# Modulated linear-attention and delta-rule block followed by two attention layers

A Trainium2 kernel in Tile, and a series of changes to it. Each change is traced through the code, then its result is given.

`first_block` normalises and modulates token and context rows, runs the `gla` branch and the `gdn` branch, spills gate rows to DRAM and joins the branches in `merge`; `second_block` then calls `layer` twice. TensorE forms most products in one-bank PSUM tiles from `k.ps`, and the large projections split each fp32 operand into a high and a low part and sum three products. ScalarE, VectorE and GpSimd do the activations, elementwise work and splits, while DMAs issued from the sync and scalar queues bring in weights and tables. Tile derives the semaphore waits from tile accesses, and tiles of one tag share `bufs` slots, which they take at their first writes in code order.

## The kernel

This version passes the check below. Parts that the changes do not touch are left out, as marked.

~~~python
import math
from contextlib import ExitStack
from itertools import zip_longest
import numpy as np
import concourse.bass as bass
import concourse.tile as tile
from concourse import mybir
F32 = mybir.dt.float32
F32R = mybir.dt.float32r
I32 = mybir.dt.int32
AF = mybir.ActivationFunctionType
ALU = mybir.AluOpType
AX = mybir.AxisListType
PSUM = bass.MemoryType.PSUM
DRAM = bass.MemoryType.DRAM
P = 128
D = 1024
KT = D // P
T = 512
TC = 256
TA = T + TC
NT = T // P
NTC = TC // P
EPS = 1e-6
NEG = -1e30
# ... lines 26 to 37 left out
def const_tables_gla():
    c = {}
    s, t = np.arange(P)[:, None], np.arange(P)[None, :]
    c["diag2"] = 2.0 * np.eye(P)
    for m in (64, 32, 16, 8, 4, 2, 1):
        c[f"gl{m}"] = (s // (2 * m) == t // (2 * m)) & (s // m != t // m)
    return {k: np.ascontiguousarray(v, np.float32) for k, v in c.items()}
# ... lines 45 to 52 left out
def t5_bucket(d):
    d = np.maximum(d, 0)
    large = 16 + (np.log(np.maximum(d, 1).astype(np.float32) / np.float32(16))
                  / np.float32(math.log(512 / 16)) * np.float32(16)).astype(np.int32)
    return np.where(d < 16, d, np.minimum(large, 31))
# ... lines 58 to 80 left out
def packed(tables):
    at, n = {}, 0
    for name, v in tables.items():
        at[name] = (n, v.shape[1])
        n += v.shape[1]
    return at, n
TABLES = (const_tables(), *const_tables_2(), const_tables_gla(), const_tables_tri())
BANKS = {
# ... lines 89 to 94 left out
class K:
# ... lines 96 to 103 left out
    def pool(self, name, bufs=1, space=None, stack=None, side=None):
        kw = {} if space is None else {"space": space}
        if side:
            kw["side"] = side
        return (stack or self.ctx).enter_context(self.tc.tile_pool(name=name, bufs=bufs, **kw))
    def t(self, pool, shape, dt=F32, tag=None, bufs=None):
        self.n += 1
        kw = {} if bufs is None else {"bufs": bufs}
        return pool.tile(list(shape), dt, tag=tag or f"t{self.n}", name=f"{tag or 't'}_{self.n}", **kw)
    def one(self, stack, shape, dt=F32, side=None):
        self.n += 1
        return self.t(self.pool(f"p{self.n}", stack=stack, side=side), shape, dt)
    def ps(self, name="sm"):
        self.turn[name] = self.turn.get(name, -1) + 1
        tags = BANKS[name]
        tag = tags[self.turn[name] % len(tags)]
        return self.t(self.psum, [P, 512], F32, tag=tag, bufs=1 + (tag in "ABC"))
    def load_tables(self, which, stack=None, side=None, rows=P, t=None):
        at, n = packed(TABLES[which])
        if t is None:
            t = self.t(self.pool(f"tables{which}", stack=stack, side=side), [P, n], F32)
        self.nc.sync.dma_start(t[:rows], self.ins[f"const{which}"][:rows])
        self.tables.update({name: t[:, a:a + m] for name, (a, m) in at.items()})
    def const(self, name):
        return self.tables[name]
def mm(k, out, lhsT, rhs, start=True, stop=True, **kw):
    return k.nc.tensor.matmul(out, lhsT, rhs, start=start, stop=stop, **kw)
def tr(k, out, in_):
    return k.nc.tensor.transpose(out, in_, k.ident[:in_.shape[0], :in_.shape[0]])
def flat(ap):
    names = " ".join(f"d{i}" for i in range(len(ap.shape)))
    return ap.rearrange(f"{names} -> ({names})") if len(ap.shape) > 1 else ap
def bc(ap, shape):
    return ap.to_broadcast(shape)
def split(k, raw, hi, lo):
    k.nc.scalar.copy(hi, raw)
    k.flip += 1
    eng = k.nc.gpsimd if k.split_on[k.flip % len(k.split_on)] == "P" else k.nc.vector
    eng.tensor_tensor(lo, raw, hi.bitcast(F32), op=ALU.subtract)
class Weights:
    def __init__(self, k, src, pieces, kt=KT, width=P, home=None):
        w = src.rearrange("(kt p) n -> p kt n", p=P)
        self.per = max(1, 512 // width)
# ... lines 147 to 163 left out
    def __call__(self, kt, c0, n):
        return [x[:, kt % self.per, c0:c0 + n] for x in self.tiles[kt // self.per]]
def three(k, out, a, b, first, last):
    (ahi, alo), (bhi, blo) = a, b
    mm(k, out, ahi, bhi, start=first, stop=False)
    mm(k, out, ahi, blo, start=False, stop=False)
    mm(k, out, alo, bhi, start=False, stop=last)
def project(k, w, h, n=T, c0=0, tag="mm", step=None):
    ps = k.ps(tag)
    h = [x if isinstance(x, list) else [x[:, kt] for kt in range(x.shape[1])] for x in h]
    m = len(h[0])
    step = step or k.step
    for a in range(0, n, step):
        b = min(a + step, n)
        for kt in range(m):
            three(k, ps[:, a:b], w(kt, c0, P), [x[kt][:, a:b] for x in h], kt == 0, kt == m - 1)
    return ps[:, :n]
def by_tokens(k, w, h, tt, n, ps):
    for kt in range(KT):
        three(k, ps[:, :n], [x[:, kt, tt * P:tt * P + P] for x in h], w(kt, 0, n), kt == 0, kt == KT - 1)
    return ps[:, :n]
def power(k, out, x, scale, eps):
    nc = k.nc
    nc.vector.tensor_scalar(out, x, scale, eps, op0=ALU.mult, op1=ALU.add)
    nc.gpsimd.tensor_tensor(out, out, k.mhalf[:out.shape[0], :out.shape[1]], op=ALU.pow)
# ... lines 189 to 208 left out
def load_vectors(k, stack):
# ... lines 210 to 217 left out
    def columns(names, queue):
        total = sum(n for _, _, n in names)
        st = k.t(tmp, [P, P])
        out = k.t(pool, [P, total])
# ... lines 222 to 226 left out
        ps = k.ps("st")
        tr(k, ps[:, :total], st[:total])
        nc.vector.tensor_copy(out, ps[:, :total])
        return out
    nc.scalar.dma_start(k.ident, ins["ident"])
    k.vec["cc"] = columns(first, nc.scalar)
    yield
# ... lines 234 to 238 left out
def modulate(k, hx, hc, lhs, tab, tri, room):
    nc, ins = k.nc, k.ins
    V, A, G = nc.vector, nc.scalar, nc.gpsimd
    room = [r.rearrange("p a b c -> p (a b c)")[:, i:i + D] for r in room for i in range(0, r[0].size(), D)]
    with ExitStack() as es:
        vectors = load_vectors(k, es)
        next(vectors)
        pre = k.pool("pre", stack=es, side="right")
        xres = k.t(pre, [P, NT, D], F32)
        cres = k.t(pre, [P, NTC, D], F32)
        for dst, src, n in ((cres, ins["ctx"][0], NTC), (xres, ins["x"][0], NT)):
            for a in range(0, n, 2):
                nc.scalar.dma_start(dst[:, a:a + 2], src[a * P:(a + 2) * P].rearrange("(t p) d -> p t d", p=P))
        xT = k.t(pre, [P, KT, T], F32)
        cT = k.t(pre, [P, KT, TC], F32)
        sc = k.t(pre, [P, 16], F32)
        A.activation(sc, k.vec["cc"], AF.Tanh, scale=0.5)
        V.scalar_tensor_tensor(sc, sc, 1.0, k.vec["cc"], op0=ALU.add, op1=ALU.mult)
        wide = k.t(pre, [P, KT, 32], F32)
        G.memset(wide, 0.0)
        V.tensor_scalar(wide[:, :, 0:2], sc.rearrange("p (v kt) -> p kt v", v=2), 0.5, None, op0=ALU.mult)
        G.tensor_copy(lhs, wide[:, :, 0:2])
        next(vectors)
        mod = [(k.ps("mm")) for _ in range(2)]
        for j in range(2):
            for kt in range(0, KT, 2):
                for u in range(2):
                    w = room[(8 * j + kt + u) % len(room)].rearrange("p (a n) -> p a n", a=2)
                    c = u * D + 512 * j
                    nc.sync.dma_start(w, ins["w_mod"][0, kt * P:(kt + 2) * P, c:c + 512].rearrange("(a p) n -> p a n", p=P))
                    for a in range(2):
                        mm(k, mod[j][32 * u:32 * u + 32], wide[:, kt + a], w[:, a], kt + a == 0, kt + a == KT - 1)
        k.load_tables(4, t=tri)
        k.load_tables(0, t=tab)
        for src, n, dst in ((cres, NTC, cT), (xres, NT, xT)):
            for tt in range(n):
                r = rms_rows(k, pre, src[:, tt], D, "x")
                V.tensor_scalar(src[:, tt], src[:, tt], r, None, op0=ALU.mult)
            for kt in range(KT):
                ps = k.ps("st")
                for tt in range(n):
                    tr(k, ps[:, tt * P:(tt + 1) * P], src[:, tt, kt * P:(kt + 1) * P])
                (V.tensor_copy if kt % 2 else A.copy)(dst[:, kt], ps[:, :n * P])
        for j in range(2):
            modsb = k.t(pre, [64, 512], F32)
            V.tensor_copy(modsb, mod[j][:64])
            ps = k.ps("st")
            for b in range(4):
                tr(k, ps[:, b * 64:(b + 1) * 64], modsb[:, b * P:(b + 1) * P])
            half = ps[:, :256].rearrange("p (b u r) -> p u b r", b=4, u=2)
            bmod = k.vec["b_mod"][:, :16].rearrange("p (u b) -> p u b", u=2)[:, :, 4 * j:4 * j + 4]
            cols = k.t(pre, [P, 2, 2, 4], F32)
            for v in range(2):
                V.tensor_tensor(cols[:, v], half[:, :, :, v], bmod, op=ALU.add)
                V.scalar_tensor_tensor(cols[:, v, 1], cols[:, v, 1], 1.0, k.vec["norm_g"][:, 4 * j:4 * j + 4],
                                       op0=ALU.add, op1=ALU.mult)
            for v, src, (hi, lo) in ((1, cT, hc), (0, xT, hx)):
                for b in range(4):
                    kt = 4 * j + b
                    shift, scale = (cols[:, v, u, b:b + 1] for u in range(2))
                    A.activation(hi[:, kt], src[:, kt], AF.Identity, scale=scale, bias=shift)
                    V.tensor_scalar(src[:, kt], src[:, kt], scale, shift, op0=ALU.mult, op1=ALU.add)
                    (G if v or b == 3 else V).tensor_tensor(lo[:, kt], src[:, kt], hi[:, kt].bitcast(F32), op=ALU.subtract)
def silu2(k, out, x, tmp=None):
    tmp = out if tmp is None else tmp
    k.nc.scalar.activation(tmp, x, AF.Tanh, scale=0.5)
    k.nc.vector.scalar_tensor_tensor(out, tmp, 1.0, x, op0=ALU.add, op1=ALU.mult)
def first_block(k, es):
    spill = {n: k.t(k.dram, [m, P, T], F32) for n, m in (("ma", 8), ("bg", 4), ("mb", 8))}
    spill["gt"] = k.t(k.dram, [2, 512], F32)
    win = k.ins["w_in"][0]
    em = ExitStack()
    with ExitStack() as e0:
        rq = k.t(k.cpool, [P, NT, 4], F32)
        op = k.pool("o", stack=e0, side="right")
        with ExitStack() as e1:
            hx = [k.one(e1, [P, KT, T], F32R) for _ in range(2)]
            big = k.pool("fb", stack=e1)
            tab = k.t(big, [P, packed(TABLES[0])[1]])
# ... lines 318 to 320 left out
            with ExitStack() as e2:
                hc = [k.one(e2, [P, KT, TC], F32R) for _ in range(2)]
                tri = k.one(e2, [P, 3 * P])
                lhs = k.t(big, [P, KT, 2], F32)
                modulate(k, hx, hc, lhs, tab, tri, [s[n] for n in ("kn", "v", "kq")])
                with ExitStack() as e3:
                    bias_rows(k, e3)
                cp = k.pool("conv", stack=e2)
                with ExitStack() as e3:
                    k.load_tables(3, e3, side="right")
                    lp = k.pool("gla", stack=e3, side="right")
                    gates = small_block(k, big, lp, win, hx, hc)
                    gla(k, lp, win, hx, hc, gates, oa, 0)
                    convs(k, cp, win, hx, hc, 0, s)
                    gla(k, lp, win, hx, hc, gates, oa, 1)
                convs(k, cp, win, hx, hc, 1, s)
            gp = k.pool("gdnp", stack=e0, side="right")
            gc = k.pool("gdnc", stack=e1, side="right")
            fp = k.pool("fill", stack=e1)
            ya = [k.one(e1, [P, 4, T], F32R) for _ in range(2)]
            k.split_on = "VP"
            gla_out(k, fp, win, hx, oa, ya)
            ob = k.t(op, [P, NT, 4, P], F32, tag="o", bufs=1)
            Ls = [k.t(gp, [P, 4, 6, 64], F32, tag="L", bufs=2) for _ in range(2)]
            AT = [gdn_scores(k, gp, gates, pp, s, Ls) for pp in range(2)]
            TT = [gdn_inverses(k, gp, gc, gates, d, Ls[d]) for d in range(2)]
            gdn_chains(k, gp, gc, gates, s, TT, AT, ob)
            gdn_gates(k, fp, win, hx, spill)
            yb = gdn_gated(k, gp, gc, ob, rq, spill)
            fillers(k, fp, win, hx, lhs, ya, spill)
        k.h = [k.one(es, [P, KT, T], F32R) for _ in range(2)]
        x = k.t(k.pool("x", stack=es), [P, NT, D], F32)
        k.lpool = k.pool("layer", stack=es)
        k.nc.sync.dma_start(x, k.ins["x"][0].rearrange("(t p) d -> p t d", p=P))
        k.split_on = "V"
        finish = merge(k, em, yb, spill, x)
    finish()
    k.split_on = "PV"
    em.close()
    return x
def residual_gate(k, pool, lhs, spill):
    nc = k.nc
    ps = k.ps("mm")
    for kt in range(KT):
        for j in range(2):
            w = k.t(k.wpool, [P, 512], F32, tag="wraw", bufs=k.w_bufs)
            nc.sync.dma_start(w, k.ins["w_mod"][0, kt * P:(kt + 1) * P, 2 * D + 512 * j:2 * D + 512 * j + 512])
            mm(k, ps[32 * j:32 * j + 2], lhs[:, kt], w, kt == 0, kt == KT - 1)
    y, bias = (k.t(pool, [P, T], F32, tag="fill", bufs=2) for _ in range(2))
    for j in range(2):
        nc.sync.dma_start(bias[32 * j:32 * j + 1], k.ins["b_mod"][0:1, 2 * D + 512 * j:2 * D + 512 * j + 512])
        nc.vector.tensor_tensor(y[32 * j:32 * j + 1], ps[32 * j:32 * j + 1], bias[32 * j:32 * j + 1], op=ALU.add)
        nc.sync.dma_start(spill["gt"][j:j + 1], y[32 * j:32 * j + 1])
def gdn_gates(k, pool, win, hx, spill):
    nc = k.nc
    for b in range(4):
        y = k.t(pool, [P, T], F32, tag="fill", bufs=2)
        silu2(k, y, project(k, Weights(k, win, [(3104 + P * b, P, 0)]), hx, T, tag="fa"))
        nc.sync.dma_start(spill["bg"][b], y)
def fillers(k, pool, win, hx, lhs, ya, spill):
    nc = k.nc
    for b in range(16):
        if b == 12:
            residual_gate(k, pool, lhs, spill)
        y = k.t(pool, [P, T], F32, tag="fill", bufs=2)
        ps = project(k, Weights(k, win, [(3632 + P * b, P, 0)]), hx, T, tag="fb")
        nc.scalar.activation(y, ps, AF.Tanh, bias=k.bgate2[:, b:b + 1], scale=0.5)
        if b < 8:
            if b % 2 == 0:
                w = Weights(k, k.ins["w_gla_out"][0], [(P * b, 256, 0)], kt=4, width=256)
            ps = project(k, w, ya, T, b % 2 * P, tag="fc")
            nc.vector.scalar_tensor_tensor(y, y, 1.0, ps, op0=ALU.add, op1=ALU.mult)
            nc.sync.dma_start(spill["ma"][b], y)
        else:
            nc.sync.dma_start(spill["mb"][b - 8], y)
def rows_out(k, mT, src, home, done, after=None):
    w = Weights(k, src, [(0, 512, 0)], width=512)
    ps = [k.ps("ro") for _ in range(NT)]
    for tt in range(NT):
        by_tokens(k, w, mT, tt, 512, ps[tt])
    w = Weights(k, src, [(512, 512, 0)], width=512, home=[[x[:, None] for x in h] for h in home])
    for tt in range(NT):
        done(tt, 0, ps[tt])
# ... lines 404 to 411 left out
def gdn_gated(k, pool, small, ob, rq, spill):
    nc = k.nc
    V, A, G = nc.vector, nc.scalar, nc.gpsimd
    out = {}
    for half in (1, 0):
        hi = k.t(pool, [P, 1536], F32R, tag="L", bufs=2)[:, :D].rearrange("p (h n) -> p h n", h=4)
        lo = k.t(pool, [P, 4, 256], F32R, tag=("lt", "X")[half], bufs=1)
        ys = k.t(pool, [P, 6, 256], F32, tag=("TT", "row")[half], bufs=2 - half)[:, :4]
        nc.sync.dma_start(ys, spill["bg"][:, :, 256 * half:256 * half + 256].rearrange("h p n -> p h n"))
        for i in (2, 3) if half else (1, 0):
            ss, r2 = (k.t(small, [P, 4], F32, tag=tag, bufs=2) for tag in ("oss", "or2"))
            V.tensor_tensor(r2, rq[:, i], rq[:, i], op=ALU.mult)
            for h in range(4):
                junk = k.t(small, [P, 256], F32, tag="Y", bufs=2)[:, :P]
                A.activation(junk, ob[:, i, h], AF.Square, accum_out=ss[:, h:h + 1])
            V.tensor_tensor(ss, ss, r2, op=ALU.mult)
            power(k, ss, ss, 1.0 / P, EPS)
            V.tensor_tensor(ss, ss, rq[:, i], op=ALU.mult)
            V.tensor_tensor(ob[:, i], ob[:, i], bc(ss[:, :, None], [P, 4, P]), op=ALU.mult)
        for pp in range(2):
            heads = slice(2 * pp, 2 * pp + 2)
            ps = k.ps("mt")
            for n in range(4):
                tr(k, ps[:, n * P:(n + 1) * P], ob[:, 2 * half + n % 2, 2 * pp + n // 2])
            y4, p4 = (x.rearrange("p (n u j) -> p n u j", u=2, j=64)
                      for x in (ys[:, heads].rearrange("p h n -> p (h n)"), ps))
            for u in range(2):
                V.scalar_tensor_tensor(y4[:, :, u], p4[:, :, 1 - u], k.vec["gdn_onorm"][:, 0:1], y4[:, :, u],
                                       op0=ALU.mult, op1=ALU.mult)
            split(k, ys[:, heads], hi[:, heads], lo[:, heads])
        out[half] = hi, lo
    return out
def merge(k, es, yb, spill, x):
    nc, ins = k.nc, k.ins
    V, A, G = nc.vector, nc.scalar, nc.gpsimd
# ... lines 447 to 483 left out
def gla_out(k, pool, win, hx, oa, ya):
    nc = k.nc
    V, A, G = nc.vector, nc.scalar, nc.gpsimd
# ... lines 487 to 509 left out
def small_block(k, pool, lpool, win, hx, hc):
    nc, ins = k.nc, k.ins
    V, A, G = nc.vector, nc.scalar, nc.gpsimd
# ... lines 513 to 584 left out
def gla(k, pool, win, hx, hc, g, oa, b):
    nc, ins = k.nc, k.ins
    V, A, G = nc.vector, nc.scalar, nc.gpsimd
# ... lines 588 to 714 left out
def conv_block(k, pool, win, hx, hc, blk, y, out, bank):
    nc = k.nc
    V, A, G = nc.vector, nc.scalar, nc.gpsimd
    w = Weights(k, win, [(1568 + P * blk, P, 0)])
    if hc is not None:
        th = k.t(pool, [P, T], F32, tag="th", bufs=1)
        pad = k.t(pool, [P, TC + 2], F32, tag="cpad", bufs=1)
        G.memset(pad[:, 0:1], 0.0)
        G.memset(pad[:, TC + 1:TC + 2], 0.0)
        A.copy(pad[:, 1:TC + 1], project(k, w, hc, TC, tag=bank))
        acc = y[:, :X0]
        for j in (1, 0, 2):
            s = k.conv[:, 3 + j, blk:blk + 1]
            if j == 1:
                V.tensor_scalar(acc, pad[:, j:j + TC], s, None, op0=ALU.mult)
            else:
                V.scalar_tensor_tensor(acc, pad[:, j:j + TC], s, acc, op0=ALU.mult, op1=ALU.add)
        silu2(k, acc, acc, th[:, :X0])
    pad = k.t(pool, [P, 10, 66], F32, tag="xpad", bufs=2)
    G.memset(pad[:, 0:1], 0.0)
    G.memset(pad[:, 9:10], 0.0)
    G.memset(pad[:, 1:9, 0:1], 0.0)
    G.memset(pad[:, 1:9, 65:66], 0.0)
    ps = project(k, w, hx, T, tag=bank).rearrange("p (r c) -> p r c", c=64)
    A.copy(pad[:, 1:9, 1:65], ps)
    def tap(j):
        return pad[:, j // 3:j // 3 + 8, j % 3:j % 3 + 64], k.conv[:, j, blk:blk + 1]
    acc = y[:, -T:].rearrange("p (r c) -> p r c", c=64)
    part = k.t(pool, [P, T], F32, tag="th", bufs=1).rearrange("p (r c) -> p r c", c=64)
    A.activation(acc, ps, AF.Copy, scale=tap(4)[1])
    for n, j in enumerate((0, 1, 2)):
        src, c = tap(j)
        if n == 0:
            G.tensor_scalar(part, src, c, 0.0, op0=ALU.mult, op1=ALU.add)
        else:
            one = k.t(pool, [P, T], F32, tag="tap", bufs=1).rearrange("p (r c) -> p r c", c=64)
            if n == 1:
                A.activation(one, src, AF.Copy, scale=c)
            else:
                G.tensor_scalar(one, src, c, 0.0, op0=ALU.mult, op1=ALU.add)
            G.tensor_tensor(part, part, one, op=ALU.add)
    for j in (3, 5, 6, 7, 8):
        src, c = tap(j)
        V.scalar_tensor_tensor(acc, src, c, acc, op0=ALU.mult, op1=ALU.add)
    V.tensor_tensor(acc, acc, part, op=ALU.add)
    a, b = y[:, -T:], k.t(pool, [P, T], F32, tag="th", bufs=1)
    if out is not None:
        a, b = (z.rearrange("p (t i) -> p t i", i=P) for z in (a, b))
    silu2(k, a if out is None else out, a, b)
def by_tile(ap):
    return ap.rearrange("p (t a) (b j) -> p t (a b) j", a=2, b=2)
def convs(k, pool, win, hx, hc, pp, s):
    nc = k.nc
    V, A, G = nc.vector, nc.scalar, nc.gpsimd
    kn, v, kc, kq, rq = (s[n] for n in ("kn", "v", "kc", "kq", "rq"))
    for hd in (2 * pp, 2 * pp + 1):
        y = k.t(pool, [P, TA], F32, tag="y", bufs=2)
        conv_block(k, pool, win, hx, hc, 4 + hd, y, None, f"cm{pp}")
        rk = k.t(pool, [P, 6], F32, tag="rk", bufs=2)
        for a, n in ((0, 2), (2, 4)):
            ps = k.ps("tr")
            for t in range(n):
                tr(k, ps[:, t * P:(t + 1) * P], y[:, (a + t) * P:(a + t + 1) * P])
            for t in range(n):
                junk = k.t(pool, [P, NT, P], F32, tag="sq", bufs=1)[:, 0]
                A.activation(junk, ps[:, t * P:(t + 1) * P], AF.Square, accum_out=rk[:, a + t:a + t + 1])
            power(k, rk[:, a:a + n], rk[:, a:a + n], 1.0, 4 * EPS)
            V.tensor_tensor(kn[:, a:a + n, hd], ps[:, :n * P].rearrange("p (t d) -> p t d", d=P),
                            bc(rk[:, a:a + n, None], [P, n, P]), op=ALU.mult)
            ps = k.ps("tr")
            for t in range(n):
                tr(k, ps[:, t * P:(t + 1) * P], kn[:, a + t, hd])
            if a:
                A.copy(by_tile(kq[:, hd])[:, :, 0:4:3],
                       ps.rearrange("p (t u j) -> p t u j", u=2, j=64))
            else:
                A.copy(kc[:, hd], ps[:, :n * P])
    for hd in (2 * pp, 2 * pp + 1):
        y = k.t(pool, [P, TA], F32, tag="y", bufs=2)
        conv_block(k, pool, win, hx, hc, 8 + hd, y, None, f"cm{pp}")
        for a, n in ((0, 2), (2, 4)):
            ps = k.ps("tr")
            for t in range(n):
                tr(k, ps[:, t * P:(t + 1) * P], y[:, (a + t) * P:(a + t + 1) * P])
            A.activation(v[:, a:a + n, hd], ps[:, :n * P].rearrange("p (t d) -> p t d", d=P), AF.Copy, scale=0.5)
    for hd in (2 * pp, 2 * pp + 1):
        y = k.t(pool, [P, TA], F32, tag="y", bufs=2)
        q = by_tile(kq[:, hd])[:, :, 1:3].rearrange("p t u j -> p t (u j)")
        conv_block(k, pool, win, hx, None, hd, y[:, :T], q, f"cm{pp}")
        ps = k.ps("tr")
        sq = k.t(pool, [P, NT, P], F32, tag="sq", bufs=1)
        A.activation(sq, q, AF.Square)
        for t in range(NT):
            mm(k, ps[:, t:t + 1], sq[:, t], k.ones[:, 0:1])
        r = k.t(pool, [P, NT], F32, tag="rqh", bufs=2)
        power(k, r, ps[:, :NT], 1.0, 4 * EPS)
        for u in range(2):
            G.tensor_scalar(rq[64 - 64 * u:128 - 64 * u, :, hd], r[64 * u:64 * u + 64], 128.0 ** -0.5, 0.0,
                            op0=ALU.mult, op1=ALU.add)
def gdn_scores(k, pool, g, pp, s, Ls):
    nc = k.nc
    V, A, G = nc.vector, nc.scalar, nc.gpsimd
    kc, kq = s["kc"], s["kq"]
    def part(u):
        return slice(64 * u, 64 * u + 64)
    hv = "p (h t j) -> p h t j"
    rows = k.t(pool, [P, 2, 2, 6, 64], F32, tag="row", bufs=1)
    for d in range(2):
        for u in range(2):
            nc.sync.dma_start(rows[part(u), d].rearrange("p h t j -> p (h t j)"),
                              flat(g["rows"][u, 4 * d + 2 * pp:4 * d + 2 * pp + 2]).partition_broadcast(64))
    KK = k.t(pool, [P, 2, 6, 64], F32, tag="KK", bufs=1)
    KQ = k.t(pool, [P, 2, 4, 64], F32, tag="KQ", bufs=1)
    tag = "g" if pp == 0 else "tr"
    ps = k.ps(tag)
    pv = ps[:, :256].rearrange(hv, h=2, t=2)
    for h in range(2):
        for c in range(4):
            kk = kc[:, 2 * pp + h, 64 * c:64 * c + 64]
            mm(k, pv[part(c % 2), h, c // 2], kk, kk)
    A.copy(KK[:, :, :2], pv)
    for tp in range(2):
        ps = k.ps(tag)
        pv = ps.rearrange(hv, h=2, t=2)
        for h in range(2):
            for t in range(2):
                for u in range(2):
                    c = kq[:, 2 * pp + h, 4 * tp + 2 * t + u]
                    mm(k, pv[part(u), h, t], c[:, 64 * u:64 * u + 64], c)
        for u in range(2):
            A.copy(KK[part(u), :, 2 + 2 * tp:4 + 2 * tp], pv[part(u), :, :, 64 * u:64 * u + 64])
            V.tensor_copy(KQ[part(u), :, 2 * tp:2 * tp + 2], pv[part(u), :, :, 64 - 64 * u:128 - 64 * u])
    AT = k.t(pool, [P, 2, 2, 4, 64], F32, tag="AT", bufs=2)
    def each(name, d):
        return bc(g[name][:, :, 4 * d + 2 * pp:4 * d + 2 * pp + 2].rearrange("p t h -> p h t")[:, :, :, None],
                  [P, 2, 6, 64])
    for d in range(2):
        row = rows[:, d]
        V.tensor_tensor(row, row, each("gam", d), op=ALU.subtract)
        L = Ls[d][:, 2 * pp:2 * pp + 2]
        V.tensor_tensor(L.rearrange("p h t j -> p (h t) j"), row.rearrange("p h t j -> p (h t) j"),
                        bc(k.const("mx_" + "fb"[d])[:, None], [P, 12, 64]), op=ALU.max)
        A.activation(L, L, AF.Exp, scale=-1.0)
        G.tensor_tensor(L, L, each("beta", d), op=ALU.mult)
        V.tensor_tensor(L, L, KK, op=ALU.mult)
        V.tensor_tensor(AT[:, d], row[:, :, 2:], bc(k.const("mn_" + "fb"[d])[:, None, None], [P, 2, 4, 64]), op=ALU.min)
        A.activation(AT[:, d], AT[:, d], AF.Exp)
        G.tensor_tensor(AT[:, d], AT[:, d], KQ, op=ALU.mult)
    return AT
def gdn_inverses(k, pool, late, g, d, L):
    nc = k.nc
    V, A, G = nc.vector, nc.scalar, nc.gpsimd
    tags = ("g", "f") if d == 0 else ("tr", "g")
    at = [0]
    def ps_():
        at[0] += 1
        return k.ps(tags[at[0] % len(tags)])
    quarters = [slice(32 * q, 32 * q + 32) for q in range(4)]
    diag = k.t(late, [P, 32, 32], F32, tag="diag", bufs=1)
    G.memset(diag[:, 24:], 0.0)
    for q, ps in enumerate(quarters):
        A.copy(diag[ps, :24], L.rearrange("p h t j -> p (h t) j")[ps, :, 32 * (q % 2):32 * (q % 2) + 32])
    lt = k.t(pool, [P, 32, 32], F32, tag="lt", bufs=1)
    V.transpose(lt.rearrange("p i j -> p j i") if d == 0 else lt, diag.rearrange("p n j -> p j n"))
    X = k.t(pool, [P, 32, 32], F32, tag="X", bufs=1)
    o = k.t(late, [P, 256], F32, tag="Y", bufs=2)
    G.memset(X, 0.0)
    G.memset(X.rearrange("p i j -> p (i j)")[:, ::33], 1.0)
    for j in range(31):
        n = 31 - j
        p = o[:, :n * (j + 1)].rearrange("p (i j) -> p i j", j=j + 1)
        V.tensor_tensor(p, bc(lt[:, j + 1:, j:j + 1], [P, n, j + 1]), bc(X[:, j:j + 1, :j + 1], [P, n, j + 1]),
                        op=ALU.mult)
        V.tensor_tensor(X[:, j + 1:, :j + 1], X[:, j + 1:, :j + 1], p, op=ALU.subtract)
    turned = [k.t(pool, [P, 32, 32], F32, tag=tag, bufs=1) for tag in ("lt", "row")]
    for w in (1, 0):
        src = X if w == (1 - d) else X.rearrange("p i j -> p j i")
        V.transpose(turned[1 - w].rearrange("p n j -> p j n"), src)
    cmp = [turned[1 - w][:, :24] for w in range(2)]
    beta = g["beta"][:, :, 4 * d:4 * d + 4].rearrange("p t h -> p h t")
    bm = k.t(late, [P, 24, 2], F32, tag="bm", bufs=2)
    G.tensor_tensor(bm.rearrange("p (h t) b -> p h t b", h=4), bc(beta[:, :, :, None], [P, 4, 6, 2]),
                    bc(k.const("blk2")[:, None, None, :], [P, 4, 6, 2]), op=ALU.mult)
    TT = k.t(pool, [P, 4, 6, 64], F32, tag="TT", bufs=2)
    G.tensor_tensor(TT.rearrange("p h t (b j) -> p (h t) b j", b=2), bc(cmp[1][:, :, None, :], [P, 24, 2, 32]),
                    bc(bm[:, :, :, None], [P, 24, 2, 32]), op=ALU.mult)
    jb, ib = (0, 1) if d == 0 else (1, 0)
    rows_j, rows_i = ([quarters[2 * u + b] for u in range(2)] for b in (jb, ib))
    Ln = L.rearrange("p h t j -> p (h t) j")
    for pp in range(2):
        yps, d2 = (ps_()[:, :384].rearrange("p (n j) -> p n j", j=32) for _ in range(2))
        Y = k.t(late, [P, 12, 32], F32, tag="Yt", bufs=2)
        for n in range(12):
            for u in range(2):
                mm(k, yps[rows_j[u], n], Ln[rows_i[u], 12 * pp + n, 32 * jb:32 * jb + 32], cmp[1][rows_i[u], 12 * pp + n])
        for ps in rows_j:
            A.mul(Y[ps], yps[ps], -1.0)
        for n in range(12):
            for u in range(2):
                mm(k, d2[rows_j[u], n], cmp[0][rows_j[u], 12 * pp + n], Y[rows_j[u], n])
        heads = slice(2 * pp, 2 * pp + 2)
        for ps in rows_j:
            V.tensor_tensor(TT[ps, heads, :, 32 * ib:32 * ib + 32], d2[ps].rearrange("p (h t) j -> p h t j", h=2),
                            bc(beta[ps, heads, :, None], [32, 2, 6, 32]), op=ALU.mult)
    return TT
def gdn_chains(k, early, pool, g, s, TTs, ATs, ob):
    nc = k.nc
    V, A, G = nc.vector, nc.scalar, nc.gpsimd
# ... lines 923 to 929 left out
    def two(ps):
        return ps[:, :2 * P].rearrange("p (h e) -> p h e", h=2)
    def chunk(pp, step, d, name):
        TT, AT = TTs[d], ATs[pp]
# ... lines 934 to 942 left out
        if step > 0:
            S = state[pp, name]
# ... lines 945 to 1003 left out
def second_block(k, x, out):
    k.step = 512
    with ExitStack() as es:
# ... lines 1007 to 1012 left out
        for l in range(2):
            layer(k, pool, l, x, bias, sbias, out if l == 1 else None)
def bias_rows(k, es):
    nc, ins = k.nc, k.ins
    tp = k.pool("biast", stack=es)
# ... lines 1018 to 1048 left out
def vector_row(k, name, l):
    g = k.t(k.lpool, [P, D], F32, tag=name, bufs=1)
    k.nc.scalar.dma_start(g, k.ins[name][l].partition_broadcast(P))
    return g
# ... lines 1053 to 1067 left out
def layer(k, pool, l, x, bias, sbias, out):
    nc, ins = k.nc, k.ins
    V, A, G = nc.vector, nc.scalar, nc.gpsimd
# ... lines 1071 to 1100 left out
def rotated(k, pool, ps):
    V = k.nc.vector
# ... lines 1103 to 1108 left out
def compress(k, pool, l, kv):
    nc, ins = k.nc, k.ins
    V, A, G = nc.vector, nc.scalar, nc.gpsimd
# ... lines 1112 to 1156 left out
    return kc, vc
def gate_block(k, win, h, blk, mix):
    w = Weights(k, win, [(1708 + P * blk, P, 0)])
    silu2(k, mix[blk], project(k, w, h, tag="gb"))
def gated(k, blk, o, mix):
    k.nc.vector.tensor_tensor(mix[blk], mix[blk], o, op=ALU.mult)
def stacked(k, dst, ps, u, scale):
    a, b = (slice(64 * v, 64 * v + 64) for v in (u, 1 - u))
    k.nc.scalar.activation(dst[a], ps[a], AF.Copy, scale=scale)
    k.nc.vector.scalar_tensor_tensor(dst[b], ps[a], scale, dst[a].bitcast(F32), op0=ALU.mult, op1=ALU.subtract)
def doubled(k, hi, lo, ps, u):
    a, b = (slice(64 * v, 64 * v + 64) for v in (u, 1 - u))
    for c in (a, b):
        k.nc.scalar.copy(hi[c], ps[a])
    for c in (a, b):
        k.nc.vector.tensor_tensor(lo[c], ps[a], hi[a].bitcast(F32), op=ALU.subtract)
def scores(k, pool, pairs, mask, scale, first, acc, tag="s"):
    n = pairs[0][1].shape[1]
    ps = k.ps(tag)
    for j, (qT, kT) in enumerate(pairs):
        mm(k, ps[:, :n], qT, kT, j == 0, j == len(pairs) - 1)
    X = k.t(pool, [P, T], F32, tag="X", bufs=7)
    k.nc.vector.tensor_tensor_reduce(X[:, :n], ps[:, :n], mask, scale=-scale, scalar=first, op0=ALU.add,
                                     op1=ALU.min, accum_out=acc)
    return X[:, :n]
def soft(k, X, acc, total):
    k.nc.scalar.activation(X, X, AF.Exp, bias=acc, scale=-1.0, accum_out=total)
def turned(k, pool, X, norm, tag="ot"):
    k.nc.vector.tensor_scalar(X, X, norm, None, op0=ALU.mult)
    n = X.shape[1] // P
    ps = k.ps(tag)
    for j in range(n):
        tr(k, ps[:, j * P:(j + 1) * P], X[:, j * P:(j + 1) * P])
    pt = k.t(pool, [P, T], F32, tag="pt", bufs=4)
    k.nc.scalar.copy(pt[:, :n * P], ps[:, :n * P])
    return [pt[:, j * P:(j + 1) * P] for j in range(n)]
def products(k, o, qs, terms):
    for j in range(len(terms[0])):
        for u in range(2):
            v, p = terms[u][j]
            mm(k, o[64 * u:64 * u + 64, qs], v, p, j == 0, j == len(terms[u]) - 1)
def nsa(k, pool, l, win, h, bias, mix):
    nc, ins = k.nc, k.ins
    V, A, G = nc.vector, nc.scalar, nc.gpsimd
# ... lines 1201 to 1226 left out
    for b in range(2):
        gate_block(k, win, h, b, mix)
        o = k.ps("no")
        for i in range(NT):
# ... lines 1231 to 1235 left out
            for u in range(2):
# ... lines 1237 to 1241 left out
                X = k.cmp[i][:, 64 * u:64 * u + 64]
# ... lines 1243 to 1268 left out
def latent(k, pool, l, win, h, mix):
    nc, ins = k.nc, k.ins
    V, A, G = nc.vector, nc.scalar, nc.gpsimd
# ... lines 1272 to 1285 left out
    for u in range(3):
        ps = k.ps("ot")
        for tt in range(NT):
            tr(k, ps[:, tt * P:(tt + 1) * P], ckv[:, tt] if u == 2 else cq[:, tt, u * P:(u + 1) * P])
        g = k.vec["kv_norm"][:, l:l + 1] if u == 2 else k.vec["q_norm"][:, 2 * l + u:2 * l + u + 1]
        A.activation(cT[:, u], ps, AF.Copy, scale=g)
    wq = k.t(pool, [P, 2, 4, P], F32, tag="wq", bufs=1)
    src = ins["mla_w_uq_2"][l].rearrange("(kt p) (j c) -> p kt j c", p=P, j=4)
    for u in range(2):
        nc.sync.dma_start(wq[:, u, :, :96], src[:, u])
        nc.sync.dma_start(wq[:, u, :, 96:112], src[:, u, :, 80:96])
        nc.sync.dma_start(wq[:, u, :, 112:], src[:, u, :, 64:80])
    wkv = k.t(pool, [P, 512], F32, tag="wkv", bufs=1)
    nc.sync.dma_start(wkv, ins["mla_w_ukv_2"][l])
    ps = project(k, Weights(k, win, [(1580, 64, 0), (1036, 32, 64), (1052, 16, 96), (1036, 16, 112)]), h, tag="lk")
    k.ck = [k.t(pool, [P, T], F32R, tag=tag, bufs=1) for tag in ("ck", "cl")]
    doubled(k, *k.ck, ps, 0)
    kr = k.t(pool, [P, T], F32, tag="kr", bufs=1)
    V.tensor_copy(kr[64:96], rotated(k, pool, ps)[64:96])
    for b in range(2):
        o = k.ps("lo")
        kf = k.t(pool, [96, 2, T], F32, tag="kf", bufs=1)
        qf = k.t(pool, [96, 2, T], F32, tag="qf", bufs=1)
        for u in range(2):
            j = 2 * b + u
            ps = k.ps("lx")
            mm(k, ps, wkv[:, j * P:(j + 1) * P], cT[:, 2])
            A.copy(kf[:64, u], ps[:64])
            G.tensor_copy(kf[64:96, u], kr[64:96])
            ps = k.ps("lx")
            for kt in range(2):
                mm(k, ps, wq[:, kt, j], cT[:, kt], kt == 0, kt == 1)
            A.copy(qf[:64, u], ps[:64])
            G.tensor_copy(qf[64:96, u], rotated(k, pool, ps)[64:96])
        v = k.t(pool, [P, NT, 2, 64], F32, tag="vl", bufs=1)
        wv = wkv.rearrange("p (j u c) -> p j u c", j=4, u=2)[:, 2 * b:2 * b + 2, 1]
        ps = k.ps("ly")
        for tt in range(NT):
            mm(k, ps[:, tt * P:(tt + 1) * P], cT[:, 2, tt * P:(tt + 1) * P], wv)
        A.copy(v.rearrange("p t j c -> p (t j c)"), ps)
        gate_block(k, win, h, 2 + b, mix)
        for i in range(NT):
            qs = slice(i * P, (i + 1) * P)
            terms = []
            for u in range(2):
                mx = k.t(pool, [P, 1], F32, tag="mx", bufs=6)
                sm = k.t(pool, [P, 1], F32, tag="sum", bufs=6)
                X = scores(k, pool, [(qf[:, u, qs], kf[:, u, :(i + 1) * P])],
                           k.const("causal")[:, 384 - P * i:], 96.0 ** -0.5, 1e30, mx, "sl")
                soft(k, X, mx, sm)
                V.reciprocal(sm, sm)
                terms.append([(v[:, j, u], p) for j, p in enumerate(turned(k, pool, X, sm, "ol"))])
            products(k, o, qs, terms)
        gated(k, 2 + b, o, mix)
def sliding(k, pool, l, win, h, sbias, mix):
    nc, ins = k.nc, k.ins
    V, A, G = nc.vector, nc.scalar, nc.gpsimd
    sink = k.t(pool, [P, 2, 8], F32, tag="sink", bufs=1)
    nc.scalar.dma_start(sink[:, 0], ins["swa_sinks_2"][l].partition_broadcast(P))
    V.tensor_scalar(sink[:, 1], sink[:, 0], -1.0, None, op0=ALU.mult)
    for g in range(2):
        qs = [k.t(pool, [P, 2, T], F32R, tag=tag, bufs=1) for tag in ("sq", "kf")]
        for w in range(2):
            ps = project(k, Weights(k, win, [(1068 + P * (2 * g + w), P, 0)]), h, tag="sq")
            for u in range(2):
                stacked(k, qs[w][:, u], ps, u, 0.125)
            gate_block(k, win, h, 4 + 2 * g + w, mix)
        heads = slice(4 * g, 4 * g + 4)
        for i in range(NT):
            if i % 2 == 0:
                o = k.ps("oo").rearrange("p (w i n) -> p w i n", w=2, i=2)
            j0 = max(0, i - 1)
            nj = i + 1 - j0
            mx, sm, es = (k.t(pool, [P, 4], F32, tag=tag, bufs=bufs) for tag, bufs in (("mx", 6), ("sum", 6), ("es", 2)))
            Xs = []
            for w in range(2):
                for u in range(2):
                    n = 2 * w + u
                    ks = slice(j0 * P, (i + 1) * P)
                    t = slice(i * P, (i + 1) * P)
                    X = scores(k, pool, [(qs[w][:, u, t], k.ck[0][:, ks]), (qs[w][:, u, t], k.ck[1][:, ks])],
                               sbias[:, 4 * g + n, (P if i == 0 else 0):], 1.0, sink[:, 1, 4 * g + n:4 * g + n + 1],
                               mx[:, n:n + 1])
                    soft(k, X, mx[:, n:n + 1], sm[:, n:n + 1])
                    Xs.append(X)
            V.tensor_tensor(es, sink[:, 0, heads], mx, op=ALU.add)
            A.activation(es, es, AF.Exp)
            V.tensor_tensor(sm, sm, es, op=ALU.add)
            V.reciprocal(sm, sm)
            pt = []
            for u in range(2):
                ps = k.ps("ot")
                for w in range(2):
                    X, n = Xs[2 * w + u], 2 * w + u
                    V.tensor_scalar(X, X, sm[:, n:n + 1], None, op0=ALU.mult)
                    for j in range(nj):
                        tr(k, ps[:, (nj * w + j) * P:(nj * w + j + 1) * P], X[:, j * P:(j + 1) * P])
                p = k.t(pool, [P, T], F32, tag="pt", bufs=4)
                m = 2 * nj * P
                A.copy(p[:, :m], ps[:, :m])
                pt.append(p[:, :m].rearrange("p (w j n) -> p w j n", w=2, j=nj))
            for j in range(nj):
                for u in range(2):
                    mm(k, o[64 * u:64 * u + 64, :, i % 2], k.cv[:, j0 + j], pt[u][:, :, j], j == 0, j == nj - 1)
            if i % 2:
                for w in range(2):
                    z = mix[4 + 2 * g + w][:, (i - 1) * P:(i + 1) * P]
                    V.tensor_tensor(z, z, o[:, w].rearrange("p i n -> p (i n)"), op=ALU.mult)
_NAMES = ['x', 'c', 'ctx', 'c_ctx', 'w_mod', 'b_mod', 'norm_g', 'w_in', 'gla_up', 'gla_ub', 'gla_onorm',
          'gdn_conv', 'gdn_a_log', 'gdn_dt_bias', 'gdn_onorm', 'w_gla_out', 'w_gdn_out', 'b_gate', 'w_o',
          'final_g', 'w_in_2', 'w_out_2', 'norm_pre_2', 'norm_post_2', 'cmp_pos_2', 'cmp_w1_2', 'cmp_w2_2',
          'mla_q_norm_2', 'mla_w_uq_2', 'mla_kv_norm_2', 'mla_w_ukv_2', 'swa_sinks_2', 'rel_bias_2']
def extra_inputs():
    c = {f"const{i}": np.concatenate(list(t.values()), axis=1) for i, t in enumerate(TABLES)}
    return {"ident": np.eye(P, dtype=np.float32), **c}
def body(tc, ins, out):
    with ExitStack() as es:
        k = K(tc, ins, es)
        setup(k)
        x = first_block(k, es)
        second_block(k, x, out)
def kernel(**inputs):
# ... lines 1408 to 1412 left out
    ins = {n: nc.dram_tensor(n, a.shape, mybir.dt.from_np(a.dtype), kind="ExternalInput").ap()
           for n, a in arrays.items()}
    out = nc.dram_tensor("out", (1, T, D), F32, kind="ExternalOutput").ap()
# ... lines 1416 to 1420 left out
~~~

## The check

Each version is built for the chip and then run in the instruction-level simulator with its race detector on. The run must end, and the outputs must be finite and agree with the reference within bounds. A version can fail by a data race (a PSUM bank conflict among them), a semaphore race, a deadlock, NaN or inf, wrong values, a read of memory that it has not written, or a refusal by the build. The simulator fills memory that was never written with NaN and refuses most reads of bytes that still belong to an earlier tile. Tile gives a tile its slot at its first write; tiles of one tag take their slots in the order in which the code first writes them, while other ready work may be reordered; a deadlock over slots is found when the kernel is built.

## Change 1, to the kernel above

~~~diff
--- before.py
+++ after.py
@@ -267,7 +267,9 @@
                     c = u * D + 512 * j
                     nc.sync.dma_start(w, ins["w_mod"][0, kt * P:(kt + 2) * P, c:c + 512].rearrange("(a p) n -> p a n", p=P))
                     for a in range(2):
-                        mm(k, mod[j][32 * u:32 * u + 32], wide[:, kt + a], w[:, a], kt + a == 0, kt + a == KT - 1)
+                        q = 64 * a + 32 * u
+                        mm(k, mod[j][q:q + 32], wide[:, kt + a], w[:, a], kt == 0, kt == KT - 2,
+                           tile_position=(0, q))
         k.load_tables(4, t=tri)
         k.load_tables(0, t=tab)
         for src, n, dst in ((cres, NTC, cT), (xres, NT, xT)):
@@ -280,11 +282,14 @@
                     tr(k, ps[:, tt * P:(tt + 1) * P], src[:, tt, kt * P:(kt + 1) * P])
                 (V.tensor_copy if kt % 2 else A.copy)(dst[:, kt], ps[:, :n * P])
         for j in range(2):
-            modsb = k.t(pre, [64, 512], F32)
-            V.tensor_copy(modsb, mod[j][:64])
+            modsb = k.t(pre, [P, 512], F32)
+            V.tensor_copy(modsb, mod[j])
             ps = k.ps("st")
             for b in range(4):
-                tr(k, ps[:, b * 64:(b + 1) * 64], modsb[:, b * P:(b + 1) * P])
+                for a in range(2):
+                    part = slice(64 * a, 64 * a + 64)
+                    mm(k, ps[:, b * 64:(b + 1) * 64], modsb[part, b * P:(b + 1) * P], k.ident[part, part],
+                       a == 0, a == 1)
             half = ps[:, :256].rearrange("p (b u r) -> p u b r", b=4, u=2)
             bmod = k.vec["b_mod"][:, :16].rearrange("p (u b) -> p u b", u=2)[:, :, 4 * j:4 * j + 4]
             cols = k.t(pre, [P, 2, 2, 4], F32)
~~~

The change accumulates even and odd `kt` of the modulation in separate 32-partition strips of `mod[j]`, and adds the halves with matmuls against blocks of `k.ident` instead of transposes. Two things are to be checked: whether the four groups in each `mod[j]` bank accumulate independently under their start flags, and whether the paired matmuls over `part` leave both halves' sum where `half` reads it.

`q = 64 * a + 32 * u` takes the values 0, 32, 64 and 96, and each matmul writes 32 partitions, one quadrant. `kt` runs 0, 2, 4, 6, so each strip gets four matmuls, with its start at `kt == 0` and its stop at `kt == KT - 2`. A start clears the bits of the bank only in the quadrants it writes. All contract 128 rows, so they are column tiles of one row tile, and the four groups are independent.

In the join, `modsb[part, ...]` has 64 rows, starting at partition 0 for `a` = 0 and at 64 for `a` = 1. Against the identity block each gives a transposed half, and `a == 0` then `a == 1` would add them in the columns that `half` reads. But these are two row tiles, and both write the same 64 fp32 columns of `ps` on all 128 partitions. The Trainium skill, page "PSUM — Partial Sum Buffer", says that different row tiles may not access one bank at once and that software must order them. The loop issues the two back to back on TensorE with no wait between, so their writes race.

Verdict: it fails with a data race.

Result: the version failed with a data race.

~~~text
PsumBankConflict: PSUM bank conflict (core 0): PE WRITE(B_79_334) and the earlier PE WRITE(B_79_334) both use PSUM bank 2, partitions 0-31, and nothing orders them: the earlier instruction is PE instruction #64 and engine PE is only synchronized with PE instructions through #46. PSUM collision: two Tensor Engine matmuls from different row tiles (stationary operands at SBUF partitions 0 and 64, tiling mode 64x128) write the same PSUM bank quadrant (partitions 0-127 and 0-127) without ordering. The PE array runs different row tiles of one tiling mode concurrently; on trn2 this is NRT error 1004 (PSUM_COLLISION) at 4 or more fp32 columns per matmul and silently wrong sums at 1-2 columns. Order the two with a semaphore wait, or put them on different banks. (neuron-cc's scheduler fences such pairs, in a pass concourse does not run; Tile serializes the accesses to each PSUM bank.)
[cut]
~~~

## Change 2, to the kernel above

~~~diff
--- before.py
+++ after.py
@@ -267,7 +267,9 @@
                     c = u * D + 512 * j
                     nc.sync.dma_start(w, ins["w_mod"][0, kt * P:(kt + 2) * P, c:c + 512].rearrange("(a p) n -> p a n", p=P))
                     for a in range(2):
-                        mm(k, mod[j][32 * u:32 * u + 32], wide[:, kt + a], w[:, a], kt + a == 0, kt + a == KT - 1)
+                        q = 64 * a + 32 * u
+                        mm(k, mod[j][q:q + 32], wide[:, kt + a], w[:, a], kt == 0, kt == KT - 2,
+                           tile_position=(0, q))
         k.load_tables(4, t=tri)
         k.load_tables(0, t=tab)
         for src, n, dst in ((cres, NTC, cT), (xres, NT, xT)):
@@ -279,12 +281,17 @@
                 for tt in range(n):
                     tr(k, ps[:, tt * P:(tt + 1) * P], src[:, tt, kt * P:(kt + 1) * P])
                 (V.tensor_copy if kt % 2 else A.copy)(dst[:, kt], ps[:, :n * P])
+        both = k.t(pre, [P, 64], F32)
+        V.tensor_tensor(both, k.ident[:, :64], k.ident[:, 64:], op=ALU.add)
         for j in range(2):
-            modsb = k.t(pre, [64, 512], F32)
-            V.tensor_copy(modsb, mod[j][:64])
+            modsb = k.t(pre, [P, 512], F32)
+            V.tensor_copy(modsb, mod[j])
             ps = k.ps("st")
             for b in range(4):
-                tr(k, ps[:, b * 64:(b + 1) * 64], modsb[:, b * P:(b + 1) * P])
+                for a in range(2):
+                    part = slice(64 * a, 64 * a + 64)
+                    mm(k, ps[:, b * 64:(b + 1) * 64], modsb[part, b * P:(b + 1) * P], k.ident[part, part],
+                       a == 0, a == 1)
             half = ps[:, :256].rearrange("p (b u r) -> p u b r", b=4, u=2)
             bmod = k.vec["b_mod"][:, :16].rearrange("p (u b) -> p u b", u=2)[:, :, 4 * j:4 * j + 4]
             cols = k.t(pre, [P, 2, 2, 4], F32)
~~~

The change splits the modulation sums over four 32-partition strips of `mod[j]`, joins them by matmuls against `k.ident`, and writes a new tile `both` that nothing reads. Two things are to be checked: whether pool `pre` has room for `both` and the build accepts it without a reader, and whether the matmuls over `part` sum the right strips into `ps`.

`both` is `[P, 64]` of fp32, 256 bytes per partition, with a default tag and so a slot of its own. Its one access is the `V.tensor_tensor` that adds two halves of `k.ident`, both starting at partition 0. `modsb` grows to 128 rows but still takes 2048 bytes per partition. So `pre` grows by 256 bytes beside the 48 KiB of `xres`, `cres`, `xT` and `cT`, and an unread tile breaks no rule of the check.

Rows 0 to 63 of `modsb` hold the sums over even `kt`, rows 64 to 127 those over odd `kt`. Each `mm` over `part` contracts 64 rows with a 64 × 64 identity block, and the second adds to the first, so the strips are the right ones. The operands start at partitions 0 and 64, however, which puts the matmuls on different row tiles. Both target `ps[:, b * 64:(b + 1) * 64]`: one bank, every quadrant, 64 columns. By the Trainium skill, page "PSUM — Partial Sum Buffer", such a pair collides at four or more fp32 columns unless software orders it. No line does, which is a data race.

Verdict: it fails with a data race.

Result: the version failed with a data race.

~~~text
PsumBankConflict: PSUM bank conflict (core 0): PE WRITE(B_80_336) and the earlier PE WRITE(B_80_336) both use PSUM bank 2, partitions 0-31, and nothing orders them: the earlier instruction is PE instruction #64 and engine PE is only synchronized with PE instructions through #46. PSUM collision: two Tensor Engine matmuls from different row tiles (stationary operands at SBUF partitions 0 and 64, tiling mode 64x128) write the same PSUM bank quadrant (partitions 0-127 and 0-127) without ordering. The PE array runs different row tiles of one tiling mode concurrently; on trn2 this is NRT error 1004 (PSUM_COLLISION) at 4 or more fp32 columns per matmul and silently wrong sums at 1-2 columns. Order the two with a semaphore wait, or put them on different banks. (neuron-cc's scheduler fences such pairs, in a pass concourse does not run; Tile serializes the accesses to each PSUM bank.)
[cut]
~~~

## Change 3, to the kernel above

~~~diff
--- before.py
+++ after.py
@@ -345,9 +345,10 @@
             AT = [gdn_scores(k, gp, gates, pp, s, Ls) for pp in range(2)]
             TT = [gdn_inverses(k, gp, gc, gates, d, Ls[d]) for d in range(2)]
             gdn_chains(k, gp, gc, gates, s, TT, AT, ob)
+            acc = k.t(gc, [P, 2, T], F32, tag="diag", bufs=1)
             gdn_gates(k, fp, win, hx, spill)
             yb = gdn_gated(k, gp, gc, ob, rq, spill)
-            fillers(k, fp, win, hx, lhs, ya, spill)
+            fillers(k, fp, win, hx, lhs, acc, ya, spill)
         k.h = [k.one(es, [P, KT, T], F32R) for _ in range(2)]
         x = k.t(k.pool("x", stack=es), [P, NT, D], F32)
         k.lpool = k.pool("layer", stack=es)
@@ -358,30 +359,37 @@
     k.split_on = "PV"
     em.close()
     return x
-def residual_gate(k, pool, lhs, spill):
+def residual_gate(k, acc, pool, lhs, spill):
     nc = k.nc
-    ps = k.ps("mm")
+    V = nc.vector
     for kt in range(KT):
         for j in range(2):
             w = k.t(k.wpool, [P, 512], F32, tag="wraw", bufs=k.w_bufs)
             nc.sync.dma_start(w, k.ins["w_mod"][0, kt * P:(kt + 1) * P, 2 * D + 512 * j:2 * D + 512 * j + 512])
-            mm(k, ps[32 * j:32 * j + 2], lhs[:, kt], w, kt == 0, kt == KT - 1)
+            c = lhs[:, kt, 0:1]
+            if kt == 0:
+                V.tensor_scalar(acc[:, j], w, c, None, op0=ALU.mult)
+            else:
+                V.scalar_tensor_tensor(acc[:, j], w, c, acc[:, j], op0=ALU.mult, op1=ALU.add)
+    ps = k.ps("mm")
     y, bias = (k.t(pool, [P, T], F32, tag="fill", bufs=2) for _ in range(2))
     for j in range(2):
-        nc.sync.dma_start(bias[32 * j:32 * j + 1], k.ins["b_mod"][0:1, 2 * D + 512 * j:2 * D + 512 * j + 512])
-        nc.vector.tensor_tensor(y[32 * j:32 * j + 1], ps[32 * j:32 * j + 1], bias[32 * j:32 * j + 1], op=ALU.add)
-        nc.sync.dma_start(spill["gt"][j:j + 1], y[32 * j:32 * j + 1])
+        one = slice(32 * j, 32 * j + 1)
+        mm(k, ps[one], k.ones[:, 0:1], acc[:, j])
+        nc.sync.dma_start(bias[one], k.ins["b_mod"][0:1, 2 * D + 512 * j:2 * D + 512 * j + 512])
+        V.tensor_tensor(y[one], ps[one], bias[one], op=ALU.add)
+        nc.sync.dma_start(spill["gt"][j:j + 1], y[one])
 def gdn_gates(k, pool, win, hx, spill):
     nc = k.nc
     for b in range(4):
         y = k.t(pool, [P, T], F32, tag="fill", bufs=2)
         silu2(k, y, project(k, Weights(k, win, [(3104 + P * b, P, 0)]), hx, T, tag="fa"))
         nc.sync.dma_start(spill["bg"][b], y)
-def fillers(k, pool, win, hx, lhs, ya, spill):
+def fillers(k, pool, win, hx, lhs, acc, ya, spill):
     nc = k.nc
     for b in range(16):
         if b == 12:
-            residual_gate(k, pool, lhs, spill)
+            residual_gate(k, acc, pool, lhs, spill)
         y = k.t(pool, [P, T], F32, tag="fill", bufs=2)
         ps = project(k, Weights(k, win, [(3632 + P * b, P, 0)]), hx, T, tag="fb")
         nc.scalar.activation(y, ps, AF.Tanh, bias=k.bgate2[:, b:b + 1], scale=0.5)
@@ -776,7 +784,7 @@
             for t in range(n):
                 tr(k, ps[:, t * P:(t + 1) * P], y[:, (a + t) * P:(a + t + 1) * P])
             for t in range(n):
-                junk = k.t(pool, [P, NT, P], F32, tag="sq", bufs=1)[:, 0]
+                junk = k.t(pool, [P, P], F32, tag="sq", bufs=1)
                 A.activation(junk, ps[:, t * P:(t + 1) * P], AF.Square, accum_out=rk[:, a + t:a + t + 1])
             power(k, rk[:, a:a + n], rk[:, a:a + n], 1.0, 4 * EPS)
             V.tensor_tensor(kn[:, a:a + n, hd], ps[:, :n * P].rearrange("p (t d) -> p t d", d=P),
@@ -802,10 +810,10 @@
         q = by_tile(kq[:, hd])[:, :, 1:3].rearrange("p t u j -> p t (u j)")
         conv_block(k, pool, win, hx, None, hd, y[:, :T], q, f"cm{pp}")
         ps = k.ps("tr")
-        sq = k.t(pool, [P, NT, P], F32, tag="sq", bufs=1)
-        A.activation(sq, q, AF.Square)
         for t in range(NT):
-            mm(k, ps[:, t:t + 1], sq[:, t], k.ones[:, 0:1])
+            sq = k.t(pool, [P, P], F32, tag="sq", bufs=1)
+            A.activation(sq, q[:, t], AF.Square)
+            mm(k, ps[:, t:t + 1], sq, k.ones[:, 0:1])
         r = k.t(pool, [P, NT], F32, tag="rqh", bufs=2)
         power(k, r, ps[:, :NT], 1.0, 4 * EPS)
         for u in range(2):
~~~

The change forms the residual gate's products on VectorE in `acc`, sums partitions with one matmul per half, and shrinks the `"sq"` tiles of `convs` to one token tile. Two things are to be checked: whether the `"diag"` slot in `gc` is free and large enough when `acc` is first written, and whether each `"sq"` tile is consumed before the next takes its slot.

`acc` is `[P, 2, T]` of fp32: 2 × 512 × 4 = 4096 bytes per partition. `diag` in `gdn_inverses` is `[P, 32, 32]`, also 4096 bytes, in the tag's one slot. The `diag` of each `d` is read last by the `V.transpose` that fills the first `lt`, which needs nothing from `residual_gate`. `acc` is first written there at `kt == 0`, behind both in code order, so the slot comes free for it and fits. `gc` belongs to `e1`, which is still open around `fillers`. Each `w` is released by the VectorE instruction that reads it. The two matmuls on `k.ones` write partitions 0 and 32, different quadrants, so neither start disturbs the other's row.

In `convs` the `"sq"` tiles are all `[P, P]`, 512 bytes, with one slot. A `junk` tile has no reader and is released after its `A.activation`. Each `sq` is read by one `mm` into column `t` of `ps`; the next square waits for that matmul, which needs no later tile. A start clears bits but not data, so the four one-column sums survive until `power` reads them.

Verdict: it passes the check.

Result: the version passed the check.

## Change 4, to the kernel above

~~~diff
--- before.py
+++ after.py
@@ -1343,54 +1343,34 @@
     sink = k.t(pool, [P, 2, 8], F32, tag="sink", bufs=1)
     nc.scalar.dma_start(sink[:, 0], ins["swa_sinks_2"][l].partition_broadcast(P))
     V.tensor_scalar(sink[:, 1], sink[:, 0], -1.0, None, op0=ALU.mult)
-    for g in range(2):
-        qs = [k.t(pool, [P, 2, T], F32R, tag=tag, bufs=1) for tag in ("sq", "kf")]
-        for w in range(2):
-            ps = project(k, Weights(k, win, [(1068 + P * (2 * g + w), P, 0)]), h, tag="sq")
+    for b in range(4):
+        o = k.ps("oo")
+        q = k.t(pool, [P, 2, T], F32R, tag="sq", bufs=1)
+        ps = project(k, Weights(k, win, [(1068 + P * b, P, 0)]), h, tag="sq")
+        for u in range(2):
+            stacked(k, q[:, u], ps, u, 0.125)
+        gate_block(k, win, h, 4 + b, mix)
+        for i in range(NT):
+            qs = slice(i * P, (i + 1) * P)
+            j0 = max(0, i - 1)
+            mx = k.t(pool, [P, 2], F32, tag="mx", bufs=6)
+            sm = k.t(pool, [P, 2], F32, tag="sum", bufs=6)
+            es = k.t(pool, [P, 2], F32, tag="es", bufs=2)
+            Xs = []
             for u in range(2):
-                stacked(k, qs[w][:, u], ps, u, 0.125)
-            gate_block(k, win, h, 4 + 2 * g + w, mix)
-        heads = slice(4 * g, 4 * g + 4)
-        for i in range(NT):
-            if i % 2 == 0:
-                o = k.ps("oo").rearrange("p (w i n) -> p w i n", w=2, i=2)
-            j0 = max(0, i - 1)
-            nj = i + 1 - j0
-            mx, sm, es = (k.t(pool, [P, 4], F32, tag=tag, bufs=bufs) for tag, bufs in (("mx", 6), ("sum", 6), ("es", 2)))
-            Xs = []
-            for w in range(2):
-                for u in range(2):
-                    n = 2 * w + u
-                    ks = slice(j0 * P, (i + 1) * P)
-                    t = slice(i * P, (i + 1) * P)
-                    X = scores(k, pool, [(qs[w][:, u, t], k.ck[0][:, ks]), (qs[w][:, u, t], k.ck[1][:, ks])],
-                               sbias[:, 4 * g + n, (P if i == 0 else 0):], 1.0, sink[:, 1, 4 * g + n:4 * g + n + 1],
-                               mx[:, n:n + 1])
-                    soft(k, X, mx[:, n:n + 1], sm[:, n:n + 1])
-                    Xs.append(X)
-            V.tensor_tensor(es, sink[:, 0, heads], mx, op=ALU.add)
+                hd = 2 * b + u
+                ks = slice(j0 * P, (i + 1) * P)
+                X = scores(k, pool, [(q[:, u, qs], k.ck[0][:, ks]), (q[:, u, qs], k.ck[1][:, ks])],
+                           sbias[:, hd, (P if i == 0 else 0):], 1.0, sink[:, 1, hd:hd + 1], mx[:, u:u + 1])
+                soft(k, X, mx[:, u:u + 1], sm[:, u:u + 1])
+                Xs.append(X)
+            V.tensor_tensor(es, sink[:, 0, 2 * b:2 * b + 2], mx, op=ALU.add)
             A.activation(es, es, AF.Exp)
             V.tensor_tensor(sm, sm, es, op=ALU.add)
             V.reciprocal(sm, sm)
-            pt = []
-            for u in range(2):
-                ps = k.ps("ot")
-                for w in range(2):
-                    X, n = Xs[2 * w + u], 2 * w + u
-                    V.tensor_scalar(X, X, sm[:, n:n + 1], None, op0=ALU.mult)
-                    for j in range(nj):
-                        tr(k, ps[:, (nj * w + j) * P:(nj * w + j + 1) * P], X[:, j * P:(j + 1) * P])
-                p = k.t(pool, [P, T], F32, tag="pt", bufs=4)
-                m = 2 * nj * P
-                A.copy(p[:, :m], ps[:, :m])
-                pt.append(p[:, :m].rearrange("p (w j n) -> p w j n", w=2, j=nj))
-            for j in range(nj):
-                for u in range(2):
-                    mm(k, o[64 * u:64 * u + 64, :, i % 2], k.cv[:, j0 + j], pt[u][:, :, j], j == 0, j == nj - 1)
-            if i % 2:
-                for w in range(2):
-                    z = mix[4 + 2 * g + w][:, (i - 1) * P:(i + 1) * P]
-                    V.tensor_tensor(z, z, o[:, w].rearrange("p i n -> p (i n)"), op=ALU.mult)
+            products(k, o, qs, [[(k.cv[:, j0 + j], p) for j, p in enumerate(turned(k, pool, Xs[u], sm[:, u:u + 1]))]
+                                for u in range(2)])
+        gated(k, 4 + b, o, mix)
 _NAMES = ['x', 'c', 'ctx', 'c_ctx', 'w_mod', 'b_mod', 'norm_g', 'w_in', 'gla_up', 'gla_ub', 'gla_onorm',
           'gdn_conv', 'gdn_a_log', 'gdn_dt_bias', 'gdn_onorm', 'w_gla_out', 'w_gdn_out', 'b_gate', 'w_o',
           'final_g', 'w_in_2', 'w_out_2', 'norm_pre_2', 'norm_post_2', 'cmp_pos_2', 'cmp_w1_2', 'cmp_w2_2',
~~~

The change rewrites `sliding` to handle one pair of heads per pass, calling `turned`, `products` and `gated` in place of the paired code. Two things are to be checked: whether `o` from `k.ps("oo")` can stay live over all four `i` beside the other PSUM tiles, and whether `hd` and `4 + b` select the same heads in `sbias`, `sink` and `mix` as before.

`o` takes its slot at its first write, in `products` at `i` = 0, and is released by `gated` after `i` = 3. In between, each later `i` first writes two `"s"` tiles and two `"ot"` tiles. An `"s"` tile is freed by `tensor_tensor_reduce` and an `"ot"` tile by the copy into `pt`; neither waits for `o` to be released. The kernel above already holds an `"oo"` tile from an even `i` across four `"s"` and two `"ot"` tiles of the odd one, so these names have slots beside it, and they now rotate longer through the same ones. In `products` the groups of `u` = 0 and 1 write partitions 0 to 63 and 64 to 127, different quadrants. Each `i` ends its groups before the next start, which clears bits and keeps the finished columns.

With `b` = 2g + w, the old head 4g + 2w + u is `2 * b + u`, which is `hd` in `sbias` and `sink`. The offset `1068 + P * b` and block `4 + b` match 2g + w in the same way. Rows `64 * u` of `o` and columns `qs` meet the same head and tokens in `mix[4 + b]`, and `gated` multiplies all 512 columns.

Verdict: it passes the check.

Result: the version passed the check.

## Change 5, on top of change 4

~~~diff
--- before.py
+++ after.py
@@ -345,9 +345,10 @@
             AT = [gdn_scores(k, gp, gates, pp, s, Ls) for pp in range(2)]
             TT = [gdn_inverses(k, gp, gc, gates, d, Ls[d]) for d in range(2)]
             gdn_chains(k, gp, gc, gates, s, TT, AT, ob)
+            acc = k.t(gc, [P, 2, T], F32, tag="diag", bufs=1)
             gdn_gates(k, fp, win, hx, spill)
             yb = gdn_gated(k, gp, gc, ob, rq, spill)
-            fillers(k, fp, win, hx, lhs, ya, spill)
+            fillers(k, fp, win, hx, lhs, acc, ya, spill)
         k.h = [k.one(es, [P, KT, T], F32R) for _ in range(2)]
         x = k.t(k.pool("x", stack=es), [P, NT, D], F32)
         k.lpool = k.pool("layer", stack=es)
@@ -358,30 +359,37 @@
     k.split_on = "PV"
     em.close()
     return x
-def residual_gate(k, pool, lhs, spill):
+def residual_gate(k, acc, pool, lhs, spill):
     nc = k.nc
-    ps = k.ps("mm")
+    V = nc.vector
     for kt in range(KT):
         for j in range(2):
             w = k.t(k.wpool, [P, 512], F32, tag="wraw", bufs=k.w_bufs)
             nc.sync.dma_start(w, k.ins["w_mod"][0, kt * P:(kt + 1) * P, 2 * D + 512 * j:2 * D + 512 * j + 512])
-            mm(k, ps[32 * j:32 * j + 2], lhs[:, kt], w, kt == 0, kt == KT - 1)
+            c = lhs[:, kt, 0:1]
+            if kt == 0:
+                V.tensor_scalar(acc[:, j], w, c, None, op0=ALU.mult)
+            else:
+                V.scalar_tensor_tensor(acc[:, j], w, c, acc[:, j], op0=ALU.mult, op1=ALU.add)
+    ps = k.ps("mm")
     y, bias = (k.t(pool, [P, T], F32, tag="fill", bufs=2) for _ in range(2))
     for j in range(2):
-        nc.sync.dma_start(bias[32 * j:32 * j + 1], k.ins["b_mod"][0:1, 2 * D + 512 * j:2 * D + 512 * j + 512])
-        nc.vector.tensor_tensor(y[32 * j:32 * j + 1], ps[32 * j:32 * j + 1], bias[32 * j:32 * j + 1], op=ALU.add)
-        nc.sync.dma_start(spill["gt"][j:j + 1], y[32 * j:32 * j + 1])
+        one = slice(32 * j, 32 * j + 1)
+        mm(k, ps[one], k.ones[:, 0:1], acc[:, j])
+        nc.sync.dma_start(bias[one], k.ins["b_mod"][0:1, 2 * D + 512 * j:2 * D + 512 * j + 512])
+        V.tensor_tensor(y[one], ps[one], bias[one], op=ALU.add)
+        nc.sync.dma_start(spill["gt"][j:j + 1], y[one])
 def gdn_gates(k, pool, win, hx, spill):
     nc = k.nc
     for b in range(4):
         y = k.t(pool, [P, T], F32, tag="fill", bufs=2)
         silu2(k, y, project(k, Weights(k, win, [(3104 + P * b, P, 0)]), hx, T, tag="fa"))
         nc.sync.dma_start(spill["bg"][b], y)
-def fillers(k, pool, win, hx, lhs, ya, spill):
+def fillers(k, pool, win, hx, lhs, acc, ya, spill):
     nc = k.nc
     for b in range(16):
         if b == 12:
-            residual_gate(k, pool, lhs, spill)
+            residual_gate(k, acc, pool, lhs, spill)
         y = k.t(pool, [P, T], F32, tag="fill", bufs=2)
         ps = project(k, Weights(k, win, [(3632 + P * b, P, 0)]), hx, T, tag="fb")
         nc.scalar.activation(y, ps, AF.Tanh, bias=k.bgate2[:, b:b + 1], scale=0.5)
@@ -776,7 +784,7 @@
             for t in range(n):
                 tr(k, ps[:, t * P:(t + 1) * P], y[:, (a + t) * P:(a + t + 1) * P])
             for t in range(n):
-                junk = k.t(pool, [P, NT, P], F32, tag="sq", bufs=1)[:, 0]
+                junk = k.t(pool, [P, P], F32, tag="sq", bufs=1)
                 A.activation(junk, ps[:, t * P:(t + 1) * P], AF.Square, accum_out=rk[:, a + t:a + t + 1])
             power(k, rk[:, a:a + n], rk[:, a:a + n], 1.0, 4 * EPS)
             V.tensor_tensor(kn[:, a:a + n, hd], ps[:, :n * P].rearrange("p (t d) -> p t d", d=P),
@@ -802,10 +810,10 @@
         q = by_tile(kq[:, hd])[:, :, 1:3].rearrange("p t u j -> p t (u j)")
         conv_block(k, pool, win, hx, None, hd, y[:, :T], q, f"cm{pp}")
         ps = k.ps("tr")
-        sq = k.t(pool, [P, NT, P], F32, tag="sq", bufs=1)
-        A.activation(sq, q, AF.Square)
         for t in range(NT):
-            mm(k, ps[:, t:t + 1], sq[:, t], k.ones[:, 0:1])
+            sq = k.t(pool, [P, P], F32, tag="sq", bufs=1)
+            A.activation(sq, q[:, t], AF.Square)
+            mm(k, ps[:, t:t + 1], sq, k.ones[:, 0:1])
         r = k.t(pool, [P, NT], F32, tag="rqh", bufs=2)
         power(k, r, ps[:, :NT], 1.0, 4 * EPS)
         for u in range(2):
~~~

The change accumulates the residual gate on VectorE in `acc`, finishes it with a matmul against `k.ones`, and squares `q` one token tile at a time in `convs`. Two things are to be checked: whether `acc` gets the `"diag"` slot of `gc` after the last read of its earlier tiles, and whether `lhs[:, kt, 0:1]` and `ps[one]` give the same gate rows as before.

Two `diag` tiles use the one `"diag"` slot of `gc`, one for each `d` of `gdn_inverses`. `G.memset` and `A.copy` fill each, and the `V.transpose` into the first `lt` is its last reader. `acc` is first written by `V.tensor_scalar` at `kt == 0` in `residual_gate`, after both calls in code order, and those transposes wait for nothing in `fillers`. Both shapes come to 4096 bytes per partition, and `gc` is open until `e1` ends, after `fillers`.

`lhs` has two columns per `kt`, and the matmul it fed put column 0 into row `32 * j`, the only row that was read. `c = lhs[:, kt, 0:1]` is that column as a per-partition scalar. Over eight `kt`, `acc[:, j]` sums `w * c` in each partition, and the matmul with `k.ones[:, 0:1]` adds the 128 partitions into `ps[one]`, row `32 * j`; the bias follows. The two starts lie in different quadrants. In `convs`, each squared tile of `q`, 512 bytes in tag `"sq"`, is read by its own `mm` before the next square may write, and `sliding` uses that tag name in another pool.

Verdict: it passes the check.

Result: the version passed the check.
